# A change to a kernel

A Trainium2 kernel in Tile. Each change is traced through the code before it is run; then its result is given, and at the end why.

## The inputs

From the reference program:

~~~python
D_MODEL = 2048
BATCH = 1
SEQ = 256
DEPTH = 1
CHUNK = 64
D_MIX = D_MODEL
D_A = D_MIX // 2
D_B = D_MIX - D_A
GROUP_DIM = 64
N_GROUPS_A = D_A // GROUP_DIM
N_GROUPS_B = D_B // GROUP_DIM
CONV_A_WIDTH = 3
CONV_B_WIDTH = 31
D_IN = 3 * D_A + 2 * D_B
D_FF = 4 * D_MODEL
EPS = 1e-6
DEPTH_2 = 2
N_A_LAYERS = DEPTH_2 // 2
N_B_LAYERS = DEPTH_2 - N_A_LAYERS
RMS_EPS = 1e-6
E_A = D_MODEL
POOL_WINDOWS = (2, 4, 8, 16)
N_POOL_GROUPS = len(POOL_WINDOWS)
POOL_GROUP_DIM = E_A // N_POOL_GROUPS
HEAD_DIM = 128
HEADS_PER_GROUP = D_MODEL // HEAD_DIM
DILATED_PAIRS = ((128, 1), (512, 4), (2048, 16))
N_DIL_GROUPS = len(DILATED_PAIRS)
E_B = HEADS_PER_GROUP * HEAD_DIM
ROPE_THETA = 10000.0
NEG_INF = -1e30
_drawn_inputs = setup_inputs
def setup_inputs(seed=0):
    out = dict(first_inputs(seed))
    for name, value in second_inputs(seed + 1).items():
        if name != "x":
            out[name + "_2"] = value
    return out
def setup_inputs(seed=0):
    import zlib
    import numpy as np
    out = dict(_drawn_inputs(seed))
    spreads = {}
    factors = {'conv_b_bias': 2.733,
     'ln_b_gain': 5.51,
     'ln_b_bias': 6.906,
     'mix_post_gain': 3.548,
     'mlp_pre_gain': 4.074,
     'mlp_post_gain': 4.588,
     'norm_kv_2': 4.753,
     'norm_b_2': 4.571}
    for name, (base, spread) in spreads.items():
        noise = np.random.default_rng([zlib.crc32(name.encode()), seed]).standard_normal(out[name].shape)
        drawn = base * np.exp(spread * noise) if base else spread * noise
        out[name] = __import__('jax').numpy.asarray(drawn.astype(out[name].dtype))
    for name, factor in factors.items():
        out[name] = (out[name] * factor).astype(out[name].dtype)
    return out
~~~

## The kernel

This version passes the check below.

~~~python
import math
from contextlib import ExitStack
import numpy as np
import concourse.bass as bass
import concourse.tile as tile
from concourse import mybir
F32 = mybir.dt.float32
F32R = mybir.dt.float32r
AF = mybir.ActivationFunctionType
ALU = mybir.AluOpType
AX = mybir.AxisListType
P, T, D, F = 128, 256, 2048, 8192
EPS = 1e-6
SUB = 1024
UNIT = 1
AHEAD = 4
LOADS = 4
N_SUB = (2048 * 5120 + 2048 * 2048 + 2 * 2048 * 8192 + 2048 * 4096 + 4 * 512 * 512
         + 2048 * 2048 * 3 + 2048 * 8192 + 2048 * 2048) // (P * SUB)
VECS = [("mix_pre_gain", 16), ("mlp_pre_gain", 16), ("norm_a_2", 16), ("scale_a_2", 16),
        ("norm_kv_2", 16), ("norm_b_2", 16), ("ln_b_gain", 8), ("ln_b_bias", 8), ("conv_b_bias", 8)]
COL, _c = {}, 0
for _n, _k in VECS:
    COL[_n] = _c
    _c += _k
COL["conv_a_w"] = _c
_c += 24
COL["conv_b_w"] = _c
_c += 248
N_COL = _c
PACE = 1.25
ATT = [((3, 6), (5, 8), (7, 11), (9, 12), 10, 14), ((3, 6), (5, 8), (7, 11), (9, 12), 10, 14)]
DILATED = ((128, 1), (512, 4), (2048, 16))
class Program:
    def __init__(self, nc, wdram, raw_pool, hl_pool):
        self.nc, self.wdram, self.raw_pool, self.hl_pool = nc, wdram, raw_pool, hl_pool
        self.items, self.specs = [], []
        self.raw, self.parts = {}, {}
        self.n_split = self.n_load = 0
        self.tasks = {}
        self.j = -1
    def sub(self, spec, fn):
        self.specs.append(spec)
        self.items.append((len(self.specs) - 1, fn))
    def do(self, fn):
        self.items.append((None, fn))
    def later(self, n, fn):
        self.tasks.setdefault(self.j + n, []).append(fn)
    def load(self):
        u = self.n_load
        if u * UNIT >= N_SUB:
            return
        self.raw[u] = self.raw_pool.tile([P, UNIT * SUB], F32, name="raw")
        self.nc.sync.dma_start(self.raw[u], self.wdram[u])
        self.n_load += 1
    def split(self):
        i = self.n_split
        u, s = divmod(i, UNIT)
        r = self.raw[u][:, s * SUB:(s + 1) * SUB]
        hi = self.hl_pool.tile([P, SUB], F32R, name="hi")
        lo = self.hl_pool.tile([P, SUB], F32R, name="lo")
        self.nc.scalar.activation(hi, r, AF.Copy)
        self.nc.vector.tensor_tensor(lo, r, hi.bitcast(F32), op=ALU.subtract)
        self.parts[i] = (hi, lo)
        self.n_split += 1
        if s == UNIT - 1:
            del self.raw[u]
            self.load()
    def ahead(self, i):
        while self.n_split <= min(i, N_SUB - 1):
            self.split()
    def run(self):
        for i, fn in self.items:
            if i is None:
                fn()
                continue
            self.ahead(min(i + AHEAD, 2 * i + 1))
            self.j = i
            fn(*self.parts.pop(i))
            self.drain(i)
        while self.tasks:
            self.j += 1
            self.drain(self.j)
    def drain(self, j):
        for t in self.tasks.pop(j, []):
            t()
def emit(tc, a, out):
    nc = tc.nc
    st = ExitStack()
    pool = lambda name, bufs, **kw: st.enter_context(tc.tile_pool(name=name, bufs=bufs, **kw))
    cst = pool("cst", 1)
    raw_pool = pool("raw", LOADS)
    hl_pool = pool("hl", AHEAD + 1)
    big = pool("big", 1)
    sm = pool("sm", 2)
    acc_pool = pool("acc", 4, space=bass.MemoryType.PSUM)
    pss_pool = pool("pss", 1, space=bass.MemoryType.PSUM)
    pst_pool = pool("pst", 2, space=bass.MemoryType.PSUM)
    st.enter_context(tc.manual_schedule())
    V, S, PE, G = nc.vector, nc.scalar, nc.tensor, nc.gpsimd
    pg = Program(nc, a["w"], raw_pool, hl_pool)
    phase = {}
    def open_pool(name):
        phase[name] = (tc.tile_pool(name=name, bufs=1), None)
        phase[name] = (phase[name][0], phase[name][0].__enter__())
        return phase[name][1]
    def close_pool(name):
        phase.pop(name)[0].__exit__(None, None, None)
    x = big.tile([P, 2, D], F32, name="x")
    opA = big.tile([P, 16, 512], F32R, name="opA")
    opB = big.tile([P, 16, 512], F32R, name="opB")
    cols = cst.tile([P, N_COL], F32, name="cols")
    cos = cst.tile([P, T], F32, name="cos")
    sin = cst.tile([P, T], F32, name="sin")
    mask = cst.tile([P, 3, T], F32, name="mask")
    ident = cst.tile([P, P], F32, name="ident")
    ones = cst.tile([P, P], F32, name="ones")
    mean_w = cst.tile([P, P], F32, name="mean_w")
    mean_c = cst.tile([P, 1], F32, name="mean_c")
    neg_half = cst.tile([P, 2], F32, name="neg_half")
    def col(name, k, n=1):
        return cols[:, COL[name] + k:COL[name] + k + n]
    def acc():
        return acc_pool.tile([P, 512], F32, name="acc")
    def pst():
        return pst_pool.tile([P, 512], F32, name="pt")
    def small(name, n=1, bufs=1):
        return sm.tile([P, n], F32, name=name, bufs=bufs)
    def junk():
        return sm.tile([P, 512], F32, name="junk", bufs=1)
    def mm_t(ac, hi, lo, op, kts, first, last, boff=0):
        n = len(kts)
        h, l = (w.rearrange("p (k c) -> p k c", k=n) for w in (hi, lo))
        for i, kt in enumerate(kts):
            for b in range(2):
                o = ac[:, b * T:(b + 1) * T]
                wh, wl = h[:, i, b * P:(b + 1) * P], l[:, i, b * P:(b + 1) * P]
                s, e = first and i == 0, last and i == n - 1
                PE.matmul(o, wh, op[:, kt, :T], start=s and b == 0, stop=False, skip_group_check=True)
                PE.matmul(o, wh, op[:, kt, T:], start=False, stop=False, skip_group_check=True)
                PE.matmul(o, wl, op[:, kt, :T], start=False, stop=e, skip_group_check=True)
    def mm_n(acs, hi, lo, op, kts, first, last, shared=False):
        n = len(kts)
        h, l = (w.rearrange("p (k c) -> p k c", k=n) for w in (hi, lo))
        for i, kt in enumerate(kts):
            for t in range(2):
                s, e = first and i == 0, last and i == n - 1
                xh, xl = op[:, kt, t * P:(t + 1) * P], op[:, kt, T + t * P:T + (t + 1) * P]
                PE.matmul(acs[t], xh, h[:, i, :], start=s and not (shared and t), stop=False, skip_group_check=True)
                PE.matmul(acs[t], xh, l[:, i, :], start=False, stop=False, skip_group_check=True)
                PE.matmul(acs[t], xl, h[:, i, :], start=False, stop=e, skip_group_check=True)
    def chunk_t(w, c0, op, evac, nk=16, r0=0, after=None):
        box = {}
        for q in range(nk // 4):
            def go(hi, lo, q=q):
                if q == 0:
                    box["ac"] = acc()
                mm_t(box["ac"], hi, lo, op(), range(4 * q, 4 * q + 4), q == 0, q == nk // 4 - 1)
                if q == nk // 4 - 1:
                    pg.later(1, lambda: evac(box["ac"]))
                if after:
                    after(q)
            pg.sub((w, r0 + 4 * q * P, 4, c0, 256), go)
    def chunk_n(w, n, op, kts, r0, evac, box=None, first=True, last=True, after=None, delay=1,
                zero=False):
        box = {} if box is None else box
        nq = len(kts) // 2
        for q in range(nq):
            def go(hi, lo, q=q):
                if q == 0 and first:
                    box["ac"] = [acc(), acc()]
                mm_n(box["ac"], hi, lo, op(), kts[2 * q:2 * q + 2], (first or zero) and q == 0, last and q == nq - 1)
                if q == nq - 1 and last:
                    pg.later(delay, lambda: evac(box["ac"], n))
                if after:
                    after(q)
            pg.sub((w, r0 + 2 * q * P, 2, n * 512, 512), go)
    def to_rstd(dst, ss, scale):
        v = small("v", ss.shape[-1])
        V.tensor_scalar(v, ss, scale, EPS, op0=ALU.mult, op1=ALU.add)
        G.tensor_tensor(dst, v, neg_half[:, :ss.shape[-1]], op=ALU.pow)
    def total(ss, name):
        s = small(name, 2)
        V.tensor_reduce(s, ss, axis=AX.X, op=ALU.add)
        return s
    blk = lambda ac: ac.rearrange("p (b t) -> p b t", b=2)
    def transposed(op, src, kt, gain, p=None):
        p = blk(pst()) if p is None else p
        for i in range(2):
            for t in range(2):
                PE.transpose(p[:, i, t * P:(t + 1) * P], src(t, kt + i), ident)
        for i in range(2):
            S.activation(op[:, kt + i, :T], p[:, i], AF.Copy, scale=col(gain, kt + i))
        for i in range(2):
            V.scalar_tensor_tensor(op[:, kt + i, T:], p[:, i], col(gain, kt + i), op[:, kt + i, :T].bitcast(F32),
                                   op0=ALU.mult, op1=ALU.subtract)
    def x_col(t, kt):
        return x[:, t, kt * P:(kt + 1) * P]
    def diagonals(r):
        dg = sm.tile([P, 2, P], F32, name="dg", bufs=1)
        for t in range(2):
            V.tensor_scalar(dg[:, t], ident, r[:, t:t + 1], None, op0=ALU.mult)
        return dg
    def row_bcast(dst, dg):
        p = pst()
        PE.matmul(p[:, :T], ones, dg.rearrange("p t q -> p (t q)"), start=True, stop=True)
        S.activation(dst, p[:, :T], AF.Copy)
    def load_bcast(dst, src):
        G.dma_start(dst, bass.AP(tensor=src.tensor, offset=src.offset, ap=[[0, P], [1, D]]))
    xs = a["x"].rearrange("(t p) d -> p t d", p=P)
    for t in range(2):
        for h in range(2):
            nc.sync.dma_start(x[:, t, h * 1024:(h + 1) * 1024], xs[:, t, h * 1024:(h + 1) * 1024])
    nc.sync.dma_start(cols, a["cols"])
    nc.sync.dma_start(ident, a["tabs"][:, 5 * T:5 * T + P])
    for _ in range(LOADS):
        pg.load()
    V.memset(ones, 1.0)
    V.memset(mean_w, 1.0 / 1024)
    V.memset(mean_c, 1.0 / 1024)
    V.memset(neg_half, -0.5)
    pa = {}
    A = open_pool("A")
    gpad = A.tile([P, 8, T + 30], F32, name="gpad")
    cv = A.tile([P, 8, T], F32, name="cv")
    V.memset(gpad[:, :, :30], 0.0)
    def norm_first():
        ss = small("ss0", 8)
        V.memset(ss, 0.0)
        for t in range(2):
            for h in range(2):
                k = 4 * t + 2 * h
                sl = slice(h * 1024, h * 1024 + 512)
                V.scalar_tensor_tensor(A.tile([P, 512], F32, name="sqv"), x[:, t, sl], 1.0, x[:, t, sl],
                                       op0=ALU.mult, op1=ALU.mult, accum_out=ss[:, k + 1:k + 2])
                S.activation(junk(), x[:, t, h * 1024 + 512:(h + 1) * 1024], AF.Square, accum_out=ss[:, k:k + 1])
        rs = small("rs0", 2)
        to_rstd(rs, total(ss.rearrange("p (t h) -> p t h", t=2), "s2"), 1.0 / D)
        return rs
    rs0 = norm_first()
    def turn_in(prep, src, gain, post=None):
        def turn(n):
            halves = [blk(acc()), blk(acc())] if n % 2 else [None, None]
            for h in range(2):
                transposed(opA, src, 4 * n + 2 * h, gain, halves[h])
            if post:
                post(n)
        def before():
            prep(0)
            prep(1)
            pg.ahead(pg.j + 1)
            turn(0)
            prep(2)
            turn(1)
        def after(q):
            if q == 0:
                prep(3)
            if q < 2:
                turn(q + 2)
        return before, after
    xn = open_pool("X").tile([P, 2, D], F32, name="xn")
    def first_prep(q):
        sl = slice(q * 512, (q + 1) * 512)
        for t in range(2):
            V.tensor_scalar(xn[:, t, sl], x[:, t, sl], rs0[:, t:t + 1], None, op0=ALU.mult)
    first_before, first_after = turn_in(first_prep, lambda t, kt: xn[:, t, kt * P:(kt + 1) * P], "mix_pre_gain")
    conv = {"ready": [], "left": {}, "product": {}, "credit": 0.0, "done": 0}
    def tap_of(k, tap):
        return gpad[:, k, tap:tap + T], col("conv_b_w", 31 * k + tap)
    def conv_start(i):
        for k in (2 * i, 2 * i + 1):
            S.activation(cv[:, k], gpad[:, k, :T], AF.Identity, scale=col("conv_b_w", 31 * k),
                         bias=col("conv_b_bias", k))
        conv["ready"].append(i)
        conv["left"][i] = list(range(1, 31))
    def conv_ops():
        left, product, later_products = conv["left"], conv["product"], []
        def scalar_op():
            if later_products:
                later_products.pop(0)()
        while conv["done"] < 4:
            now = [i for i in conv["ready"] if left[i] or product.get(i)][:2]
            if not now:
                yield None
                continue
            while later_products:
                scalar_op()
            adds = [(i, product[i].pop(0)) for i in now if product.get(i)]
            taps = [(i, left[i].pop(0)) for i in now if left[i]]
            if len(now) == 2:
                for i in now:
                    if left[i]:
                        tap = left[i].pop(0)
                        p = phase["PR"][1].tile([P, 2, T], F32, name="prod", bufs=8)
                        product.setdefault(i, []).append(p)
                        for b in range(2):
                            g, w = tap_of(2 * i + b, tap)
                            later_products.append(lambda p=p, b=b, g=g, w=w: S.activation(
                                p[:, b], g, AF.Copy, scale=w))
            for i, tap in taps:
                for k in (2 * i, 2 * i + 1):
                    g, w = tap_of(k, tap)
                    V.scalar_tensor_tensor(cv[:, k], g, w, cv[:, k], op0=ALU.mult, op1=ALU.add)
                    scalar_op()
                    yield 0.4
            for i, p in adds:
                V.tensor_tensor(cv[:, 2 * i:2 * i + 2], cv[:, 2 * i:2 * i + 2], p, op=ALU.add)
                scalar_op()
                yield 0.6
            for i in now:
                if not left[i] and not product.get(i):
                    n = conv["done"]
                    pg.later(3, lambda i=i, n=n: ln_sum(i, n == 0, n == 3))
                    conv["done"] += 1
        ln_schedule()
    ops = conv_ops()
    def conv_step(us):
        conv["credit"] += us
        while conv["credit"] > 0:
            cost = next(ops, None)
            if cost is None:
                conv["credit"] = 0.0
            else:
                conv["credit"] -= cost
    def ev_gate(i, ac):
        pa["sig"] = A.tile([P, 2, T], F32, name="sig")
        S.activation(pa["sig"], blk(ac), AF.Sigmoid)
        if i == 3:
            S.activation(small("warm"), neg_half[:, :1], AF.Silu)
    def ev_val(i, ac):
        V.tensor_tensor(gpad[:, 2 * i:2 * i + 2, 30:], blk(ac), pa["sig"], op=ALU.mult)
        conv_start(i)
    def ev_c(i, ac):
        pa["c"] = A.tile([P, 2, T], F32, name="c")
        S.activation(pa["c"], blk(ac), AF.Copy)
    def ev_va(i, ac):
        u = A.tile([P, 2, T + 2], F32, name="cvp", bufs=2)
        V.memset(u[:, :, :2], 0.0)
        V.tensor_tensor(u[:, :, 2:], blk(ac), pa["c"], op=ALU.mult)
        y = pa["ya"] = A.tile([P, 2, T], F32, name="ya", bufs=2)
        for b in range(2):
            S.activation(y[:, b], u[:, b, :T], AF.Copy, scale=col("conv_a_w", 3 * (2 * i + b)))
        for tap in (1, 2):
            for b in range(2):
                V.scalar_tensor_tensor(y[:, b], u[:, b, tap:tap + T], col("conv_a_w", 3 * (2 * i + b) + tap),
                                       y[:, b], op0=ALU.mult, op1=ALU.add)
    def to_parts(op, kt, y):
        S.activation(op[:, kt:kt + 2, :T], y, AF.Copy)
        V.tensor_tensor(op[:, kt:kt + 2, T:], y, op[:, kt:kt + 2, :T].bitcast(F32), op=ALU.subtract)
    def ev_b(i, ac):
        y = pa["ya"]
        V.tensor_tensor(y, blk(ac), y, op=ALU.mult)
        to_parts(opB, 2 * i, y)
    getA, getB = (lambda: opA), (lambda: opB)
    def open_products():
        close_pool("X")
        open_pool("PR")
    order = []
    for i in range(4):
        order += [(4096 + 256 * i, ev_gate, i), (3072 + 256 * i, ev_val, i)]
    for i in range(4):
        order += [(1024 + 256 * i, ev_c, i), (2048 + 256 * i, ev_va, i), (256 * i, ev_b, i)]
    first_before()
    for n, (c0, ev, i) in enumerate(order):
        def after(q, n=n):
            if n == 0:
                first_after(q)
            conv_step(PACE)
        chunk_t("w_in", c0, getA, lambda ac, ev=ev, i=i: ev(i, ac), after=after)
        if n == 0:
            pg.do(open_products)
    ln = {}
    def ln_sum(i, first, last):
        if first:
            ln["mean"] = pst()[:, :T]
        for k in (2 * i, 2 * i + 1):
            PE.matmul(ln["mean"], mean_w, cv[:, k], start=first and k == 2 * i, stop=last and k == 2 * i + 1)
    def ln_center():
        m = ln["mean"].unsqueeze(1).to_broadcast([P, 2, T])
        for k in range(0, 8, 2):
            V.tensor_tensor(cv[:, k:k + 2], cv[:, k:k + 2], m, op=ALU.subtract)
            S.activation(gpad[:, k:k + 2, :T], cv[:, k:k + 2], AF.Square)
    def ln_tree():
        V.tensor_tensor(gpad[:, :4, :T], gpad[:, :4, :T], gpad[:, 4:, :T], op=ALU.add)
        V.tensor_tensor(gpad[:, :2, :T], gpad[:, :2, :T], gpad[:, 2:4, :T], op=ALU.add)
    def ln_var():
        p = pst()
        for t in range(2):
            for k in range(2):
                PE.matmul(p[:, t:t + 1], gpad[:, k, t * P:(t + 1) * P], mean_c, start=k == 0, stop=k == 1)
        r = small("lnr", 2)
        to_rstd(r, p[:, :2], 1.0)
        ln["r"] = diagonals(r)
    def ln_rstd():
        ln["rstd"] = A.tile([P, T], F32, name="rstd")
        row_bcast(ln["rstd"], ln["r"])
    def ln_out(k):
        r = ln["rstd"].unsqueeze(1).to_broadcast([P, 2, T])
        V.tensor_tensor(cv[:, k:k + 2], cv[:, k:k + 2], r, op=ALU.mult)
        for i in range(2):
            S.activation(cv[:, k + i], cv[:, k + i], AF.Silu, scale=col("ln_b_gain", k + i),
                         bias=col("ln_b_bias", k + i))
        to_parts(opB, 8 + k, cv[:, k:k + 2])
    B = {}
    def ln_schedule():
        for d, f in ((4, ln_center), (5, ln_tree), (7, ln_var), (9, ln_rstd)):
            pg.later(d, f)
        for k, d in enumerate((10, 10, 11, 11)):
            pg.later(d, lambda k=k: ln_out(2 * k))
    def ev_out(acs, n):
        if "og" not in B:
            pool_b = phase["BC"][1]
            B["og"] = pool_b.tile([P, 2, D], F32, name="o")
            B["ss"] = small("ssB", 8).rearrange("p (t n) -> p t n", t=2)
        sl = slice(n * 512, (n + 1) * 512)
        for t in range(2):
            S.activation(junk(), acs[t], AF.Square, accum_out=B["ss"][:, t, n:n + 1])
        def gain():
            for t in range(2):
                V.tensor_tensor(B["og"][:, t, sl], acs[t], B["gbc"][:, sl], op=ALU.mult)
        if n == 3:
            B["last_gain"] = gain
        else:
            gain()
    def open_bc():
        close_pool("PR")
        close_pool("A")
        pb = open_pool("BC")
        B["gbc"] = pb.tile([P, D], F32, name="gbc")
        load_bcast(B["gbc"], a["mix_post_gain"])
    boxes = [{}, {}, {}]
    def box_2():
        ps = pss_pool.tile([P, 4, T], F32, name="ps").rearrange("p g k -> p (g k)")
        boxes[2]["ac"] = [ps[:, :512], ps[:, 512:]]
    for n in range(3):
        if n == 2:
            pg.do(box_2)
        chunk_n("w_out", n, getB, range(8), 0, ev_out, boxes[n], n < 2, False, zero=n == 2,
                after=(lambda q: conv_step(PACE if q else 1e3)) if n == 0 else None)
    pg.do(open_bc)
    for n in range(3):
        chunk_n("w_out", n, getB, range(8, 16), 1024, ev_out, boxes[n], False, True)
    chunk_n("w_out", 3, getB, range(16), 0, ev_out, delay=0)
    def residual(factor, n):
        sl = slice(n * 512, (n + 1) * 512)
        for t in range(2):
            V.scalar_tensor_tensor(x[:, t, sl], B["og"][:, t, sl], factor[:, t:t + 1], x[:, t, sl],
                                                 op0=ALU.mult, op1=ALU.add)
    def squares(n, ss):
        sl = slice(n * 512, (n + 1) * 512)
        for t in range(2):
            S.activation(junk(), x[:, t, sl], AF.Square, accum_out=ss[:, t, n:n + 1])
    def sums(name):
        return small(name, 8).rearrange("p (t n) -> p t n", t=2)
    def mix_end():
        B["rs1"] = small("rs1", 2)
        to_rstd(B["rs1"], total(B["ss"], "totB"), 1.0 / D)
        B["last_gain"]()
        B["ss2"] = sums("ss2")
        mix_before()
    def mix_post(n):
        pg.later(n + 1, lambda: squares(n, B["ss2"]))
        if n == 3:
            pg.later(5, mix_sums)
    def mix_sums():
        load_bcast(B["gbc"], a["mlp_post_gain"])
        ms = small("ms2", 2)
        V.tensor_scalar(ms, total(B["ss2"], "totB"), 1.0 / D, EPS, op0=ALU.mult, op1=ALU.add)
        B["r2"] = small("r2", 2)
        V.reciprocal(B["r2"], ms)
        B["r4"] = small("r4", 2)
        V.tensor_tensor(B["r4"], B["r2"], B["r2"], op=ALU.mult)
    mix_before, mix_after = turn_in(lambda n: residual(B["rs1"], n), x_col, "mlp_pre_gain", mix_post)
    pg.do(mix_end)
    def ev_up(i, ac):
        pb = phase["BC"][1]
        r = pb.tile([P, 512], F32, name="r", bufs=2)
        S.activation(r, ac, AF.Relu)
        V.tensor_tensor(r, r, r, op=ALU.mult)
        to_parts(opB, 2 * i, blk(r))
    def ev_down(e, acs, n):
        sl = slice(n * 512, (n + 1) * 512)
        if e == 0 and n == 0:
            B["o"] = B["og"]
        o = B["o"]
        for t in range(2):
            if e == 0:
                S.activation(o[:, t, sl], acs[t], AF.Copy)
                continue
            V.tensor_tensor(o[:, t, sl], acs[t], o[:, t, sl], op=ALU.add)
            if e == 3:
                S.activation(junk(), o[:, t, sl], AF.Square, accum_out=B["ss3"][:, t, n:n + 1])
        def gain():
            for t in range(2):
                V.tensor_tensor(o[:, t, sl], o[:, t, sl], B["gbc"][:, sl], op=ALU.mult)
        if e == 3 and n < 3:
            gain()
        B["last_gain"] = gain
    def mlp_end():
        v = small("v3", 2)
        V.tensor_tensor(v, total(B["ss3"], "totB"), B["r4"], op=ALU.mult)
        r = small("rs3", 2)
        to_rstd(r, v, 1.0 / D)
        B["last_gain"]()
        B["f3"] = small("f3", 2)
        V.tensor_tensor(B["f3"], r, B["r2"], op=ALU.mult)
        B["ss4"] = sums("ss4")
        mlp_before()
    def mlp_post(n):
        pg.later(2, lambda: squares(n, B["ss4"]))
        if n == 3:
            pg.later(2, a_norm)
            pg.later(3, a_bcast)
    mlp_before, mlp_after = turn_in(lambda n: residual(B["f3"], n), x_col, "norm_a_2", mlp_post)
    def a_norm():
        B["rs4"] = small("rs4", 2)
        to_rstd(B["rs4"], total(B["ss4"], "totB"), 1.0 / D)
        B["dg"] = diagonals(B["rs4"])
    def a_bcast():
        B["rb"] = sm.tile([P, T], F32, name="rb", bufs=1)
        row_bcast(B["rb"], B["dg"])
    for e in range(4):
        for i in range(8):
            after = None
            if e == 0 and i == 0:
                after = mix_after
            chunk_t("w_up", 2048 * e + 256 * i, getA, lambda ac, i=i: ev_up(i, ac), after=after)
        if e == 3:
            def ss3():
                B["ss3"] = small("ss3", 8).rearrange("p (t n) -> p t n", t=2)
            pg.do(ss3)
        for n in range(4):
            chunk_n("w_down", n, getB, range(16), 2048 * e, lambda acs, n, e=e: ev_down(e, acs, n),
                    delay=0 if (e, n) == (3, 3) else 1)
    pg.do(mlp_end)
    Dd = {}
    def open_d():
        close_pool("BC")
        pd = open_pool("D")
        G.dma_start(cnt, a["tabs"][:, 5 * T + P:5 * T + P + 64])
        G.dma_start(cos, a["tabs"][:, :T])
        G.dma_start(sin, a["tabs"][:, T:2 * T])
        G.dma_start(mask, a["tabs"][:, 2 * T:5 * T].rearrange("p (g k) -> p g k", g=3))
        Dd["u"] = [pd.tile([P, 2, T + 16], F32, name=f"u{i}") for i in range(2)]
        for u in Dd["u"]:
            V.memset(u[:, :, :16], 0.0)
        Dd["s"] = [pd.tile([P, 2, T + 16], F32, name=f"s{i}") for i in range(2)]
    def rb2():
        return B["rb"].unsqueeze(1).to_broadcast([P, 2, T])
    def ev_u(g, h, ac):
        w = 2 << g
        pd = phase["D"][1]
        if h == 0:
            Dd["pool", g] = pd.tile([P, 4, 512], F32R, name="pooled", bufs=2)
        u = Dd["u"][h]
        V.tensor_tensor(u[:, :, 16:], blk(ac), rb2(), op=ALU.mult)
        src, step, n = u, 1, 0
        lo = 16 - w
        while step < w:
            dst = Dd["s"][n % 2]
            lo2 = lo + step
            V.tensor_tensor(dst[:, :, lo2:], src[:, :, lo2:], src[:, :, lo2 - step:T + 16 - step], op=ALU.add)
            src, step, lo, n = dst, 2 * step, lo2, n + 1
        c = Dd["s"][n % 2]
        V.tensor_tensor(src[:, :, 16:16 + w - 1], src[:, :, 16:16 + w - 1],
                        cnt[:, 16 * g:16 * g + w - 1].unsqueeze(1).to_broadcast([P, 2, w - 1]), op=ALU.mult)
        V.scalar_tensor_tensor(c[:, :, 16:], src[:, :, 16:], 1.0 / w, u[:, :, 16:], op0=ALU.mult, op1=ALU.subtract)
        to_parts(Dd["pool", g], 2 * h, c[:, :, 16:])
    def ev_ga(g, h, ac):
        pd = phase["D"][1]
        if h == 0:
            Dd["gate", g] = pd.tile([P, 4, T], F32, name="gate", bufs=2)
        t = Dd["gate", g][:, 2 * h:2 * h + 2]
        V.tensor_tensor(t, blk(ac), rb2(), op=ALU.mult)
        S.activation(t, t, AF.Silu)
    def ev_grp(g, h, ac):
        pd = phase["D"][1]
        y = pd.tile([P, 2, T], F32, name="y", bufs=2)
        for b in range(2):
            k = 4 * g + 2 * h + b
            V.scalar_tensor_tensor(y[:, b], ac[:, b * T:(b + 1) * T], col("scale_a_2", k),
                                   Dd["gate", g][:, 2 * h + b], op0=ALU.mult, op1=ALU.mult)
        to_parts(opB, 4 * g + 2 * h, y)
    cnt = cst.tile([P, 64], F32, name="cnt")
    for g in range(4):
        for h in range(2):
            after = None
            if g == 0 and h == 0:
                after = mlp_after
            chunk_t("w_in_a_2", 512 * g + 256 * h, getA, lambda ac, g=g, h=h: ev_u(g, h, ac), after=after)
            if g == 0 and h == 0:
                pg.do(open_d)
        for h in range(2):
            chunk_t("w_in_a_2", 2048 + 512 * g + 256 * h, getA, lambda ac, g=g, h=h: ev_ga(g, h, ac))
        for h in range(2):
            chunk_t(f"w_grp_a_2:{g}", 256 * h, lambda g=g: Dd["pool", g], lambda ac, g=g, h=h: ev_grp(g, h, ac), nk=4)
    E = {}
    def ev_outa(acs, n):
        if n == 0:
            E["ss5"] = small("ss5", 8).rearrange("p (t n) -> p t n", t=2)
        sl = slice(n * 512, (n + 1) * 512)
        for t in range(2):
            V.tensor_tensor(x[:, t, sl], acs[t], x[:, t, sl], op=ALU.add)
            S.activation(junk(), x[:, t, sl], AF.Square, accum_out=E["ss5"][:, t, n:n + 1])
        def turn():
            for k in (4 * n, 4 * n + 2):
                transposed(opA, x_col, k, "norm_kv_2")
        pg.later(1, turn)
        if n == 3:
            pg.later(1, kv_norm)
            pg.later(2, kv_diagonals)
            pg.later(3, kv_bcast)
    def kv_norm():
        E["rs5"] = small("rs5", 2)
        to_rstd(E["rs5"], total(E["ss5"], "totB"), 1.0 / D)
    def kv_diagonals():
        E["dg"] = diagonals(E["rs5"])
    def kv_bcast():
        E["rb"] = sm.tile([P, T], F32, name="rb", bufs=1)
        row_bcast(E["rb"], E["dg"])
        V.tensor_tensor(cos, cos, E["rb"], op=ALU.mult)
        V.tensor_tensor(sin, sin, E["rb"], op=ALU.mult)
    for n in range(4):
        chunk_n("w_out_a_2", n, getB, range(16), 0, ev_outa)
    def open_e():
        close_pool("D")
        pe = open_pool("E")
        pq = open_pool("Q")
        E["kT"] = pq.tile([P, 2, 512], F32R, name="kT")
        E["qT"] = [pq.tile([P, 2, 512], F32R, name=f"qT{g}") for g in range(3)]
        E["pt"] = pe.tile([P, 2, 4, P], F32R, name="pt")
        V.memset(E["pt"][:, :, 0].bitcast(F32), 0.0)
    pg.do(open_e)
    def ev_rope(dst, ac):
        pe = phase["E"][1]
        sw = pe.tile([P, 2, T], F32, name="sw", bufs=1)
        S.activation(sw[:64], blk(ac)[64:], AF.Copy)
        S.activation(sw[64:], blk(ac)[:64], AF.Copy)
        r = pe.tile([P, 2, T], F32, name="ra", bufs=1)
        V.tensor_tensor(r, blk(ac), cos.unsqueeze(1).to_broadcast([P, 2, T]), op=ALU.mult)
        V.tensor_tensor(sw, sw, sin.unsqueeze(1).to_broadcast([P, 2, T]), op=ALU.mult)
        V.tensor_tensor(r, r, sw, op=ALU.add)
        to_parts(dst, 0, r)
    def ev_v(hp, ac):
        v = E["v", hp] = phase["E"][1].tile([P, 2, 2, 256], F32R, name="v", bufs=2)
        for t in range(2):
            r = E["rs5"][:, t:t + 1]
            p = ac[:, t * 256:(t + 1) * 256]
            S.activation(v[:, t, 0], p, AF.Copy, scale=r)
            V.scalar_tensor_tensor(v[:, t, 1], p, r, v[:, t, 0].bitcast(F32), op0=ALU.mult, op1=ALU.subtract)
    def chunk_v(hp, after=None):
        box = {}
        for q in range(4):
            def go(hi, lo, q=q):
                if q == 0:
                    box["ac"] = acc()
                ac = box["ac"]
                mm_n([ac[:, :256], ac[:, 256:]], hi, lo, opA, range(4 * q, 4 * q + 4), q == 0, q == 3, True)
                if q == 3:
                    pg.later(1, lambda: ev_v(hp, ac))
                if after:
                    after(q)
            pg.sub(("w_v_2", 4 * q * P, 4, 256 * hp, 256), go)
    def ev_gb(hp, ac):
        pe = phase["E"][1]
        t = E["gate", hp] = pe.tile([P, 2, T], F32, name="gate", bufs=2)
        V.tensor_tensor(t, blk(ac), E["rb"].unsqueeze(1).to_broadcast([P, 2, T]), op=ALU.mult)
        S.activation(t, t, AF.Silu)
    isq = 1.0 / math.sqrt(128)
    def scores(b, qt):
        pe = phase["E"][1]
        ps = pss_pool.tile([P, 4, T], F32, name="ps")
        nk = T if qt else P
        for g in range(3):
            q = E["qT"][g]
            qh, ql = q[:, b, qt * P:(qt + 1) * P], q[:, b, T + qt * P:T + (qt + 1) * P]
            PE.matmul(ps[:, g], qh, E["kT"][:, b, :T], start=True, stop=False)
            PE.matmul(ps[:, g], qh, E["kT"][:, b, T:], start=False, stop=False)
            PE.matmul(ps[:, g], ql, E["kT"][:, b, :T], start=False, stop=True)
        s = pe.tile([P, 3, T], F32, name="sc", bufs=1)
        nm, sm_, rc = (pe.tile([P, 1], F32, name=n_, bufs=2) for n_ in ("nm", "esum", "rc"))
        m = mask if qt else mask[:, :, P:]
        V.tensor_tensor_reduce(s[:, :, :nk], ps[:, :3, :nk], m, -isq, 3.0e38, op0=ALU.add, op1=ALU.min, accum_out=nm)
        S.activation(s[:, :, :nk], s[:, :, :nk], AF.Exp, scale=-1.0, bias=nm, accum_out=sm_)
        V.reciprocal(rc, sm_)
        V.tensor_tensor(s[:, 0, :nk], s[:, 0, :nk], s[:, 1, :nk], op=ALU.add)
        V.tensor_tensor(s[:, 0, :nk], s[:, 0, :nk], s[:, 2, :nk], op=ALU.add)
        p = E["p", b, qt] = pe.tile([P, T], F32, name="p", bufs=2)
        V.tensor_scalar(p[:, :nk], s[:, 0, :nk], rc, None, op0=ALU.mult)
    def turn_p(b, qt):
        s = E["p", b, qt]
        p = pst()
        if qt:
            PE.transpose(p[:, :P], s[:, P:], ident)
            PE.transpose(p[:, P:2 * P], s[:, :P], ident)
            src, dst = p[:, :2 * P].rearrange("p (k q) -> p k q", k=2), E["pt"][:, :, 1::2]
        else:
            PE.transpose(p[:, :P], s[:, :P], ident)
            src, dst = p[:, :P].unsqueeze(1), E["pt"][:, :, 2:3]
        S.activation(dst[:, 0], src, AF.Copy)
        V.tensor_tensor(dst[:, 1], src, dst[:, 0].bitcast(F32), op=ALU.subtract)
    def pv(hp, b):
        pe = phase["E"][1]
        if b == 0:
            E["mg", hp] = pe.tile([P, 2, 512], F32R, name="mg", bufs=4)
        p = pst()
        o = p[:, :T]
        pt = E["pt"].rearrange("p l k q -> p l (k q)")
        for k, c in ((0, 256), (1, 0)):
            vh, vl = (E["v", hp][:, k, i, b * P:(b + 1) * P] for i in range(2))
            PE.matmul(o, vh, pt[:, 0, c:c + T], start=k == 0, stop=False)
            PE.matmul(o, vh, pt[:, 1, c:c + T], start=False, stop=False)
            PE.matmul(o, vl, pt[:, 0, c:c + T], start=False, stop=k == 1)
        mg = E["mg", hp]
        m = pe.tile([P, T], F32, name="m", bufs=1)
        V.tensor_tensor(m, o, E["gate", hp][:, b], op=ALU.mult)
        S.activation(mg[:, b, :T], m, AF.Copy)
        V.tensor_tensor(mg[:, b, T:], m, mg[:, b, :T].bitcast(F32), op=ALU.subtract)
    def schedule_attention(hp):
        for i, (at, turn) in enumerate(ATT[hp == 7][:4]):
            b, qt = divmod(i, 2)
            pg.later(at, lambda b=b, qt=qt: scores(b, qt))
            pg.later(turn, lambda b=b, qt=qt: turn_p(b, qt))
        for b in range(2):
            pg.later(ATT[hp == 7][4 + b], lambda b=b: pv(hp, b))
    def ev_outb(acs, n):
        sl = slice(n * 512, (n + 1) * 512)
        for t in range(2):
            V.tensor_tensor(x[:, t, sl], acs[t], x[:, t, sl], op=ALU.add)
    def out_b(hp, n_hp=2):
        for n in range(4):
            box = {}
            for i in range(n_hp):
                chunk_n("w_out_b_2", n, lambda i=i: E["mg", hp + i], range(2), 256 * (hp + i), ev_outb, box,
                        i == 0, i == n_hp - 1, delay=0)
    def w_gate(hp):
        chunk_t("w_in_b_2", 3 * 2048 + 256 * hp, getB, lambda ac: ev_gb(hp, ac))
    def second_operand(q):
        if q == 0:
            for i, d in enumerate((2, 3, 3, 5, 6, 7, 7, 8)):
                pg.later(d, lambda i=i: transposed(opB, x_col, 2 * i, "norm_b_2"))
    for hp in range(8):
        c0 = 256 * hp
        if 0 < hp < 7:
            w_gate(hp)
        if hp:
            chunk_v(hp)
        chunk_t("w_k_2", c0, getA, lambda ac: ev_rope(E["kT"], ac), after=None if hp else second_operand)
        if hp == 0:
            chunk_v(hp)
        if hp == 0:
            w_gate(hp)
        for g in range(3):
            def after(q, g=g, hp=hp):
                if g == 2 and q == 3:
                    schedule_attention(hp)
            chunk_t("w_in_b_2", 2048 * g + c0, getB, lambda ac, g=g: ev_rope(E["qT"][g], ac), after=after)
        if hp == 7:
            w_gate(hp)
        if hp in (2, 4):
            out_b(hp - 2)
    out_b(4, 3)
    def open_final():
        close_pool("Q")
        E["gbc"] = open_pool("Z").tile([P, D], F32, name="gbc")
        load_bcast(E["gbc"], a["norm_f_2"])
    last = []
    def last_sub(n):
        def go(hi, lo):
            last.append((hi, lo))
            last_half(0, n)
        pg.sub(("w_out_b_2", 256 * 7, 2, n * 512, 512), go)
    def last_half(t, n):
        sl = slice(n * 512, (n + 1) * 512)
        hi, lo = last[n]
        ac = acc()
        mg = E["mg", 7]
        for i in range(2):
            xh, xl = mg[:, i, t * P:(t + 1) * P], mg[:, i, T + t * P:T + (t + 1) * P]
            wh, wl = hi[:, i * 512:(i + 1) * 512], lo[:, i * 512:(i + 1) * 512]
            PE.matmul(ac, xh, wh, start=i == 0, stop=False)
            PE.matmul(ac, xh, wl, start=False, stop=False)
            PE.matmul(ac, xl, wh, start=False, stop=i == 1)
        if n == 0:
            E["ss6", t] = small(f"ss6{t}", 4)
        V.tensor_tensor(x[:, t, sl], ac, x[:, t, sl], op=ALU.add)
        S.activation(junk(), x[:, t, sl], AF.Square, accum_out=E["ss6", t][:, n:n + 1])
        if n:
            last_gain(t, n - 1)
    def last_gain(t, n):
        sl = slice(n * 512, (n + 1) * 512)
        V.tensor_tensor(x[:, t, sl], x[:, t, sl], E["gbc"][:, sl], op=ALU.mult)
    def finish(t):
        s = small(f"tot6{t}")
        V.tensor_reduce(s, E["ss6", t], axis=AX.X, op=ALU.add)
        rs = small(f"rs6{t}")
        to_rstd(rs, s, 1.0 / D)
        last_gain(t, 3)
        od = out.rearrange("(t p) d -> p t d", p=P)
        for n in range(4):
            sl = slice(n * 512, (n + 1) * 512)
            if n % 2:
                S.activation(x[:, t, sl], x[:, t, sl], AF.Copy, scale=rs)
            else:
                V.tensor_scalar(x[:, t, sl], x[:, t, sl], rs, None, op0=ALU.mult)
            nc.sync.dma_start(od[:, t, sl], x[:, t, sl])
    pg.do(open_final)
    for n in range(4):
        last_sub(n)
    def tail():
        last_half(1, 0)
        last_half(1, 1)
        finish(0)
        last_half(1, 2)
        last_half(1, 3)
        finish(1)
    pg.do(tail)
    pg.run()
    assert len(pg.specs) == N_SUB, (len(pg.specs), N_SUB)
    close_pool("Z")
    close_pool("E")
    st.close()
    return pg.specs
def tables():
    t = np.zeros((P, 5 * T + P + 64), np.float32)
    inv = (1.0 / (np.float32(10000.0) ** (np.arange(0, 128, 2, dtype=np.float32) / np.float32(128)))).astype(np.float32)
    ang = (np.arange(T, dtype=np.float32)[:, None] * inv[None, :]).astype(np.float32)
    c, s = np.cos(ang).T, np.sin(ang).T
    t[:, :T] = np.concatenate([c, c])
    t[:, T:2 * T] = np.concatenate([-s, s])
    d = (P + np.arange(P))[:, None] - np.arange(T)[None, :]
    for g, (w, dil) in enumerate(DILATED):
        ok = (d >= 0) & (d <= w) & (d % dil == 0)
        t[:, (2 + g) * T:(3 + g) * T] = np.where(ok, 0.0, -1e30)
    t[:, 5 * T:5 * T + P] = np.eye(P)
    for g in range(4):
        w = 2 << g
        t[:, 5 * T + P + 16 * g:5 * T + P + 16 * g + w - 1] = w / np.arange(1, w)
    return t
def weights(name, inputs):
    name, _, g = name.partition(":")
    w = np.asarray(inputs[name])
    if g:
        return w[0, int(g)]
    return w[0] if w.ndim == 3 else w
def pack(specs, inputs):
    w = np.empty((N_SUB // UNIT, P, UNIT * SUB), np.float32)
    for j, (name, r0, nk, c0, nc_) in enumerate(specs):
        m = weights(name, inputs)[r0:r0 + nk * P, c0:c0 + nc_]
        w[j // UNIT, :, (j % UNIT) * SUB:(j % UNIT + 1) * SUB].reshape(P, nk, nc_)[:] = \
            m.reshape(nk, P, nc_).transpose(1, 0, 2)
    return w
def kernel(**inputs):
    import concourse.bacc as bacc
    from concourse.bass_utils import run_bass_kernel_spmd
    nc = bacc.Bacc("TRN2", target_bir_lowering=False, num_devices=1)
    cols = [np.asarray(inputs[n]).reshape(k, P).T for n, k in VECS]
    cols.append(np.asarray(inputs["conv_a_w"])[0].reshape(3, 8, P).transpose(2, 1, 0).reshape(P, 24))
    cols.append(np.asarray(inputs["conv_b_w"])[0].reshape(31, 8, P).transpose(2, 1, 0).reshape(P, 248))
    arrays = {
        "x": np.asarray(inputs["x"]).reshape(T, D),
        "cols": np.concatenate(cols, axis=1),
        "tabs": tables(),
        "mix_post_gain": np.asarray(inputs["mix_post_gain"]).reshape(D),
        "mlp_post_gain": np.asarray(inputs["mlp_post_gain"]).reshape(D),
        "norm_f_2": np.asarray(inputs["norm_f_2"]).reshape(D),
    }
    a = {n: nc.dram_tensor(f"in_{n}_dram", v.shape, F32, kind="ExternalInput").ap() for n, v in arrays.items()}
    a["w"] = nc.dram_tensor("in_w_dram", (N_SUB // UNIT, P, UNIT * SUB), F32, kind="ExternalInput").ap()
    out = nc.dram_tensor("out_0_dram", (T, D), F32, kind="ExternalOutput").ap()
    with tile.TileContext(nc) as tc:
        specs = emit(tc, a, out)
    feeds = {f"in_{n}_dram": np.ascontiguousarray(v) for n, v in arrays.items()}
    feeds["in_w_dram"] = pack(specs, inputs)
    r = run_bass_kernel_spmd(nc, [feeds], core_ids=[0])
    return r.results[0]["out_0_dram"].reshape(1, T, D)
~~~

## The check

Each version is built for the chip and then run in the instruction-level simulator with its race detector on. The run must end, and the outputs must be finite and agree with the reference within bounds. A version can fail by a data race, a semaphore race, a deadlock, NaN or inf, wrong values, a read of memory that it has not written, or a refusal by the build. The simulator fills memory that was never written with NaN and refuses most reads of bytes that still belong to an earlier tile. Tile gives a tile its slot at its first write; tiles of one tag take their slots in the order in which the code first writes them, while other ready work may be reordered; a deadlock over slots is found when the kernel is built.

## Change 1, to the kernel above

~~~diff
--- before.py
+++ after.py
@@ -39,11 +39,11 @@
         self.n_split = self.n_load = 0
         self.tasks = {}
         self.j = -1
-    def sub(self, spec, fn):
+    def sub(self, spec, fn, hold=0):
         self.specs.append(spec)
-        self.items.append((len(self.specs) - 1, fn))
+        self.items.append((len(self.specs) - 1, fn, hold))
     def do(self, fn):
-        self.items.append((None, fn))
+        self.items.append((None, fn, 0))
     def later(self, n, fn):
         self.tasks.setdefault(self.j + n, []).append(fn)
     def load(self):
@@ -70,11 +70,11 @@
         while self.n_split <= min(i, N_SUB - 1):
             self.split()
     def run(self):
-        for i, fn in self.items:
+        for i, fn, hold in self.items:
             if i is None:
                 fn()
                 continue
-            self.ahead(min(i + AHEAD, 2 * i + 1))
+            self.ahead(min(i + AHEAD - hold, 2 * i + 1))
             self.j = i
             fn(*self.parts.pop(i))
             self.drain(i)
@@ -175,6 +175,34 @@
                 if after:
                     after(q)
             pg.sub((w, r0 + 2 * q * P, 2, n * 512, 512), go)
+    def chunk_n_last(w, n, op, kts, r0, evac):
+        box = {}
+        nq = len(kts) // 2
+        def half(t, ks, hi, lo, last):
+            h, l = (w.rearrange("p (k c) -> p k c", k=2) for w in (hi, lo))
+            ac = box["ac"][t]
+            for i, kt in enumerate(ks):
+                xh, xl = op()[:, kt, t * P:(t + 1) * P], op()[:, kt, T + t * P:T + (t + 1) * P]
+                PE.matmul(ac, xh, h[:, i, :], start=False, stop=False, skip_group_check=True)
+                PE.matmul(ac, xh, l[:, i, :], start=False, stop=False, skip_group_check=True)
+                PE.matmul(ac, xl, h[:, i, :], start=False, stop=last and i == 1, skip_group_check=True)
+        for q in range(nq):
+            def go(hi, lo, q=q):
+                ks = kts[2 * q:2 * q + 2]
+                if q == 0:
+                    box["ac"] = [acc(), acc()]
+                if q < nq - 2:
+                    mm_n(box["ac"], hi, lo, op(), ks, q == 0, False)
+                    return
+                half(0, ks, hi, lo, q == nq - 1)
+                if q == nq - 2:
+                    box["held"] = ks, hi, lo
+                    return
+                evac(0, box["ac"][0])
+                half(1, *box["held"], False)
+                half(1, ks, hi, lo, True)
+                evac(1, box["ac"][1])
+            pg.sub((w, r0 + 2 * q * P, 2, n * 512, 512), go, int(q == nq - 1))
     def to_rstd(dst, ss, scale):
         v = small("v", ss.shape[-1])
         V.tensor_scalar(v, ss, scale, EPS, op0=ALU.mult, op1=ALU.add)
@@ -245,9 +273,10 @@
                 transposed(opA, src, 4 * n + 2 * h, gain, halves[h])
             if post:
                 post(n)
-        def before():
-            prep(0)
-            prep(1)
+        def before(ready=False):
+            if not ready:
+                prep(0)
+                prep(1)
             pg.ahead(pg.j + 1)
             turn(0)
             prep(2)
@@ -418,10 +447,7 @@
         def gain():
             for t in range(2):
                 V.tensor_tensor(B["og"][:, t, sl], acs[t], B["gbc"][:, sl], op=ALU.mult)
-        if n == 3:
-            B["last_gain"] = gain
-        else:
-            gain()
+        gain()
     def open_bc():
         close_pool("PR")
         close_pool("A")
@@ -440,12 +466,36 @@
     pg.do(open_bc)
     for n in range(3):
         chunk_n("w_out", n, getB, range(8, 16), 1024, ev_out, boxes[n], False, True)
-    chunk_n("w_out", 3, getB, range(16), 0, ev_out, delay=0)
-    def residual(factor, n):
+    sl3 = slice(1536, 2048)
+    def mix_last(t, ac):
+        B["ac", t] = ac
+        S.activation(junk(), ac, AF.Square, accum_out=B["ss"][:, t, 3:4])
+        if t:
+            ends_meet(mix_factor)
+            for t in range(2):
+                V.tensor_tensor(B["og"][:, t, sl3], B["ac", t], B["gbc"][:, sl3], op=ALU.mult)
+    def mix_factor(t):
+        s = small("totB", bufs=2)
+        V.tensor_reduce(s, B["ss"][:, t], axis=AX.X, op=ALU.add)
+        B["f", t] = small("rs1", bufs=2)
+        to_rstd(B["f", t], s, 1.0 / D)
+        yield
+    def ends_meet(factor):
+        f0, f1 = factor(0), factor(1)
+        next(f0)
+        next(f0, None)
+        residual(0, (0,))
+        next(f1)
+        residual(1, (0,))
+        next(f1, None)
+        residual(0, (1,))
+        residual(1, (1,))
+    chunk_n_last("w_out", 3, getB, range(16), 0, mix_last)
+    def residual(n, tiles=(0, 1)):
         sl = slice(n * 512, (n + 1) * 512)
-        for t in range(2):
-            V.scalar_tensor_tensor(x[:, t, sl], B["og"][:, t, sl], factor[:, t:t + 1], x[:, t, sl],
-                                                 op0=ALU.mult, op1=ALU.add)
+        for t in tiles:
+            V.scalar_tensor_tensor(x[:, t, sl], B["og"][:, t, sl], B["f", t], x[:, t, sl],
+                                   op0=ALU.mult, op1=ALU.add)
     def squares(n, ss):
         sl = slice(n * 512, (n + 1) * 512)
         for t in range(2):
@@ -453,11 +503,8 @@
     def sums(name):
         return small(name, 8).rearrange("p (t n) -> p t n", t=2)
     def mix_end():
-        B["rs1"] = small("rs1", 2)
-        to_rstd(B["rs1"], total(B["ss"], "totB"), 1.0 / D)
-        B["last_gain"]()
         B["ss2"] = sums("ss2")
-        mix_before()
+        mix_before(True)
     def mix_post(n):
         pg.later(n + 1, lambda: squares(n, B["ss2"]))
         if n == 3:
@@ -470,7 +517,7 @@
         V.reciprocal(B["r2"], ms)
         B["r4"] = small("r4", 2)
         V.tensor_tensor(B["r4"], B["r2"], B["r2"], op=ALU.mult)
-    mix_before, mix_after = turn_in(lambda n: residual(B["rs1"], n), x_col, "mlp_pre_gain", mix_post)
+    mix_before, mix_after = turn_in(residual, x_col, "mlp_pre_gain", mix_post)
     pg.do(mix_end)
     def ev_up(i, ac):
         pb = phase["BC"][1]
@@ -493,25 +540,34 @@
         def gain():
             for t in range(2):
                 V.tensor_tensor(o[:, t, sl], o[:, t, sl], B["gbc"][:, sl], op=ALU.mult)
-        if e == 3 and n < 3:
+        if e == 3:
             gain()
-        B["last_gain"] = gain
     def mlp_end():
-        v = small("v3", 2)
-        V.tensor_tensor(v, total(B["ss3"], "totB"), B["r4"], op=ALU.mult)
-        r = small("rs3", 2)
+        B["ss4"] = sums("ss4")
+        mlp_before(True)
+    def mlp_last(t, ac):
+        o = B["o"]
+        V.tensor_tensor(o[:, t, sl3], ac, o[:, t, sl3], op=ALU.add)
+        S.activation(junk(), o[:, t, sl3], AF.Square, accum_out=B["ss3"][:, t, 3:4])
+        if t:
+            ends_meet(mlp_factor)
+            for t in range(2):
+                V.tensor_tensor(o[:, t, sl3], o[:, t, sl3], B["gbc"][:, sl3], op=ALU.mult)
+    def mlp_factor(t):
+        s, v = small("totB", bufs=2), small("v3", bufs=2)
+        V.tensor_reduce(s, B["ss3"][:, t], axis=AX.X, op=ALU.add)
+        V.tensor_tensor(v, s, B["r4"][:, t:t + 1], op=ALU.mult)
+        r = small("rs3", bufs=2)
         to_rstd(r, v, 1.0 / D)
-        B["last_gain"]()
-        B["f3"] = small("f3", 2)
-        V.tensor_tensor(B["f3"], r, B["r2"], op=ALU.mult)
-        B["ss4"] = sums("ss4")
-        mlp_before()
+        yield
+        B["f", t] = small("f3", bufs=2)
+        V.tensor_tensor(B["f", t], r, B["r2"][:, t:t + 1], op=ALU.mult)
     def mlp_post(n):
         pg.later(2, lambda: squares(n, B["ss4"]))
         if n == 3:
             pg.later(2, a_norm)
             pg.later(3, a_bcast)
-    mlp_before, mlp_after = turn_in(lambda n: residual(B["f3"], n), x_col, "norm_a_2", mlp_post)
+    mlp_before, mlp_after = turn_in(residual, x_col, "norm_a_2", mlp_post)
     def a_norm():
         B["rs4"] = small("rs4", 2)
         to_rstd(B["rs4"], total(B["ss4"], "totB"), 1.0 / D)
@@ -530,8 +586,10 @@
                 B["ss3"] = small("ss3", 8).rearrange("p (t n) -> p t n", t=2)
             pg.do(ss3)
         for n in range(4):
-            chunk_n("w_down", n, getB, range(16), 2048 * e, lambda acs, n, e=e: ev_down(e, acs, n),
-                    delay=0 if (e, n) == (3, 3) else 1)
+            if (e, n) == (3, 3):
+                chunk_n_last("w_down", n, getB, range(16), 2048 * e, mlp_last)
+            else:
+                chunk_n("w_down", n, getB, range(16), 2048 * e, lambda acs, n, e=e: ev_down(e, acs, n))
     pg.do(mlp_end)
     Dd = {}
     def open_d():
~~~

### Trace

1. Hunks in order.
- `sub`, `do`, `run`: items get a third field `hold`; look-ahead becomes `i + AHEAD - hold`. Touches tags `hi`, `lo`, `raw`.
- `chunk_n_last`: new, eight subs; two `acc` banks; the last two subs are finished one token half at a time.
- `before(ready)`: may skip `prep(0)`, `prep(1)`.
- `ev_out`: `gain()` always runs.
- `mix_last`, `mix_factor`, `ends_meet`: [P,1] factors `B["f", t]`; tags `totB`, `rs1` with bufs=2. `residual(n, tiles)` reads them.
- `mix_end`, `turn_in`: the factor and `last_gain` leave.
- `ev_down`, `mlp_end`, `mlp_last`, `mlp_factor`: the same for the MLP; tags `totB`, `v3`, `rs3`, `f3` with bufs=2.
- Last `w_down` chunk goes through `chunk_n_last`.

2. Item tuples. `sub` and `do` both append three fields and `run` unpacks three. `pg.sub(..., go, int(q == nq - 1))` passes hold 1 on the last sub only. Eight subs come from `range(16)`, as in `chunk_n`, with the same spec, so the `N_SUB` assert and `pack` are unaffected.

3. Do `hi`/`lo` slots deadlock? The pool has AHEAD+1 = 5. Let the last sub be i. At i-1, `ahead(i+3)` splits i+3, whose slot comes from i-2, already consumed. `box["held"]` keeps i-1. At i, `ahead(i+3)` adds nothing; live parts are i-1, i, i+1, i+2, i+3, exactly five. `half(1, *box["held"], False)` and `half(1, ks, hi, lo, True)` are then emitted. `mix_end` calls `pg.ahead(pg.j + 1)`, already met. At i+1, `ahead(i+5)` splits i+4 and i+5 into the slots of i-1 and i, whose last readers stand earlier in the code. Without the hold, i+4 would have come before the held reads; `hold` puts it behind them. `raw` loads keep following splits one for one.

4. Accumulation arithmetic. q=0: `mm_n(..., q == 0, False)` gives each bank one `start`. q=1..5 go through `mm_n` without start. q=6: half 0 on kts 12,13, then return. q=7: half 0 on 14,15 with stop at i=1, evac(0); half 1 on held 12,13, then 14,15. Both halves see all sixteen kts, with products xh·h, xh·l, xl·h. The token slices `t*P` and `T+t*P` match `mm_n`. `w` inside the generator expression is a fresh name. The argument order (t, ks, hi, lo, last) fits `held = ks, hi, lo`.

5. PSUM. Each acc tile is [P,512] F32, one bank, so evac(0) reading bank ac0 while TensorE writes ac1 is not a collision under the PSUM page's bank × quadrant rule. The start flag clears only its own bank. Rotation over four: ac0, ac1, then `turn(1)` takes two, then the first `w_up` acc wants ac0's slot. The last reader of ac0 is the `B["og"]` multiply in `mix_last` at t=1, emitted before. Earlier accs of chunk 2 (mix: in `pss`; mlp: two accs) are evacuated at delay 1, the drain after q=0. No wait cycle forms.

6. Are the sums complete before `mix_factor`? `B["ss"]` columns 0..2 come from `ev_out` for n 0,1,2, the last drained after q=0 of chunk 3. Column 3 for t=0 is written by `mix_last(0, ...)`, for t=1 by the call that then runs `ends_meet`. `B["ss3"][:, t]` fills the same way, after `pg.do(ss3)`. The reductions take [P,4] to [P,1].

7. `ends_meet`, by hand for mlp. next(f0): s, v, r for t=0, yield; next(f0, None): f3 for t=0, `B["f",0]`; residual chunk 0 tile 0. next(f1): r for t=1; residual chunk 1 tile 0; next(f1, None): `B["f",1]`; residual chunks 0 and 1 on tile 1. Every `B["f", t]` is set before its read. For mix the key is set before the yield. The two `rs1` and two `f3` tiles live together in two slots. `v` has one slot, released by the pow before the next write.

8. Are residual inputs gained? Chunks 0 and 1 of `og` had `gain()` in `ev_out`, or in `ev_down` with e == 3. Chunk 2 too, at delay 1. Chunk 3 is multiplied after `ends_meet`, and read by `prep(3)` in `after(0)`, later. With `ready=True`, prep 0 and 1 are not doubled; `before` does turn(0), prep(2), turn(1). The first norm calls `first_before()` with False. So each chunk gets its residual exactly once. The mlp squares come before the gain, as in the old `ev_down`. `load_bcast(B["gbc"], mlp_post_gain)` is in `mix_sums`, after chunk 3's gain.

9. Names removed. `B["last_gain"]`, `B["rs1"]`, `B["f3"]` have no remaining reader in the printed code. `B["r4"]`, `B["r2"]` are written in `mix_sums`, long before the mlp end; slices `[:, t:t+1]` are [P,1]. `B["og"]` exists since `ev_out` n=0. `sl3` is set at emit level before any run.

10. Operand legality. The mix multiply has one PSUM input and one SBUF input. `to_rstd` on GpSimd reads only SBUF `v` and `neg_half[:, :1]`. The residual's scalar is [P,1]. All starts are partition 0, so no quadrant mismatch.

11. Tag `totB` is now asked for with bufs=2 at [P,1] and, through `total`, bufs=1 at [P,2]. Does it matter? With one slot or two the code is correct: each tile is consumed before the next is written. Whether the builder objects to differing bufs is not printed, and the Trainium skill does not say.

12. Space. Phase E+Q is tight, so in bytes with 32-byte padding: cst 8544, raw 16384, hl 40960, big 81920: 147808. sm: junk 2048, dg 1024, rb 1024, 27 small tags now with 32 slots 1024: 5120. E: pt 4096, sw 2048, ra 2048, v 8192, gate 4096, sc 3072, nm/esum/rc 192, p 2048, mg 16384, m 1024: 43200. Q: 16384. Total 212512. The SBUF page's 224 KiB less 16 KiB is about 208 KiB, in effect about 212,800, so about 300 bytes remain, after a growth of 160. It fits, narrowly.

13. Weighing. Values, slots, banks and order all close. The riskiest new access is the held `hi`/`lo` pair read one sub later; `self.ahead(min(i + AHEAD - hold, 2 * i + 1))` keeps the split of i+4 behind that read. Remaining doubts are a builder check on `totB` and unseen small allocations against about 300 bytes. The forecast is that the version passes.

Verdict before the run: it passes the check (chance of passing: 85 in 100).

### Result

The version was refused by the build.

~~~text
AssertionError: In a pool, same tags must have the same bufs, align_bytes and offset, but bufs 1 != 2 or align_bytes 32 != 32 or offset None != None for totB
  line 86, in drain: t()
  line 515, in mix_sums: V.tensor_scalar(ms, total(B["ss2"], "totB"), 1.0 / D, EPS, op0=ALU.mult, op1=ALU.add)
  line 211, in total: s = small(name, 2)
  line 128, in small: return sm.tile([P, n], F32, name=name, bufs=bufs)
~~~

## Trying a fix

Step 11 names the fault and leaves it as a doubt. In the message, bufs 1 is the request for `totB` from `total` in `mix_sums`; bufs 2 is the tag's earlier count, from `mix_factor`. `mlp_factor` makes the same slip, so both must ask for one slot.

~~~diff
--- before.py
+++ after.py
@@ -476,5 +476,5 @@
                 V.tensor_tensor(B["og"][:, t, sl3], B["ac", t], B["gbc"][:, sl3], op=ALU.mult)
     def mix_factor(t):
-        s = small("totB", bufs=2)
+        s = small("totB")
         V.tensor_reduce(s, B["ss"][:, t], axis=AX.X, op=ALU.add)
         B["f", t] = small("rs1", bufs=2)
@@ -555,5 +555,5 @@
                 V.tensor_tensor(o[:, t, sl3], o[:, t, sl3], B["gbc"][:, sl3], op=ALU.mult)
     def mlp_factor(t):
-        s, v = small("totB", bufs=2), small("v3", bufs=2)
+        s, v = small("totB"), small("v3", bufs=2)
         V.tensor_reduce(s, B["ss3"][:, t], axis=AX.X, op=ALU.add)
         V.tensor_tensor(v, s, B["r4"][:, t:t + 1], op=ALU.mult)
~~~

Every `totB` request now has one slot. VectorE reads the first token half's sum in `to_rstd` or in the `v3` multiply before the second `tensor_reduce` writes, so the slot closes no wait cycle. `rs1`, `v3`, `rs3` and `f3` are each asked for with bufs=2 only. Step 12's total shrinks by 32 bytes. What remains is a later fault that the refusal hid, in the held halves or the space count; none shows in the code. Chance of passing: 90 in 100.

The patched version passed the check.

The run confirms that one slot for `totB` at all its sites satisfies the builder and the simulator; the patched version was not run on a chip. The patch cures the fault. It gives up only the second `totB` slot: VectorE already reads each sum before it writes the next. "both must ask for one slot" is too strong: a separate tag for the [P,1] sums would also have one count.

## Why change 1 failed

The rule comes from the message: within a pool, tiles of one tag must agree in bufs, align_bytes and offset. Differing widths are not in its list. `small` passes its `name` and `bufs` to `sm.tile`, so equal names share a tag. Before change 1 every `totB` tile came through `total`, which leaves `bufs` at its default, and that uniformity protected `mix_sums`.

On a chip. The build refuses this version, so no program exists and nothing reaches a chip.

The trace in hindsight. Step 11 stood on the right spot. It treated the two counts as harmless because one slot or two would compute correctly, and left the builder's view as a residual doubt, to which the forecast gave little weight. What was assumed is that a tag may have two buffer counts. The printed code pointed the other way: in the kernel before the change each tag of a pool keeps one `bufs` at all its sites, such as `rb` with `bufs=1` in `a_bcast` and in `kv_bcast`. A tag that owns `bufs` shared slots has no meaning for two counts.

Step 13 named the held `hi`/`lo` pair as the riskiest access, while the certain build failure lay in step 11. The patched version keeps that held pair as it was and passes. The sums of step 12, recounted, hold for the failing version: 212512 bytes, about 300 below the limit of about 212,800. The patched version needs 212480, which leaves 32 more. No other tag in `sm` has two counts.

To carry over. When a change adds or alters a request under an existing tag, list every call that uses that tag in the same pool, including calls through helpers with a default such as `small` and `total`, and compare `bufs`, and `align_bytes` and `offset` where they are given. A mismatch is refused even where one slot or two would give the same values.
